# A change to a kernel

A Trainium2 kernel in raw Bass. Each change is traced through the code before it is run; then its result is given, and at the end why.

## The inputs

From the reference program:

~~~python
D_MODEL = 1024
BATCH = 1
SEQ = 256
DEPTH = 2
HG_HEADS = 4
HG_DK = 128
HG_DV = 128
HG_WIDTH = HG_HEADS * HG_DV
HG_CHUNK = 64
DA_HEADS = 4
DA_HEAD_DIM = 64
DA_V_DIM = 2 * DA_HEAD_DIM
DA_WIDTH = DA_HEADS * DA_V_DIM
Q_BLOCK = 128
D_FF = 2816
N_EXPERTS = 8
TOP_K = 2
D_FF_EXPERT = 3584
N_DENSE = (DEPTH + 1) // 2
N_MOE = DEPTH // 2
ADA_CHUNKS = 6
EPS = 1e-6
IN_SIZES = (HG_HEADS * HG_DK, HG_HEADS * HG_DK, HG_WIDTH, HG_WIDTH,
            DA_HEADS * 2 * DA_HEAD_DIM, DA_HEADS * 2 * DA_HEAD_DIM, DA_WIDTH,
            D_MODEL, D_MODEL)
D_IN = sum(IN_SIZES)
MLA_HEADS = 8
MLA_NOPE_DIM = 64
MLA_ROPE_DIM = 32
MLA_V_DIM = 64
MLA_Q_RANK = 384
MLA_KV_RANK = 256
MLA_QK_DIM = MLA_NOPE_DIM + MLA_ROPE_DIM
MOBA_HEADS = 8
MOBA_HEAD_DIM = 64
MOBA_WIDTH = MOBA_HEADS * MOBA_HEAD_DIM
MOBA_BLOCK = 256
MOBA_TOPK = 3
MOBA_Q_CHUNK = 16
CONV_CH = 512
CONV_WIDTH = 31
FFN_CONV_WIDTH = 3
ATTN_Q_BLOCK = 128
ROPE_THETA = 10000.0
NORM_EPS = 1e-6
N_BRANCH = 3
def setup_inputs(seed=0):
    out = dict(first_inputs(seed))
    for name, value in second_inputs(seed + 1).items():
        if name != "x":
            out[name + "_2"] = value
    return out
def setup_inputs(seed=0):
    import zlib
    import numpy as np
    out = dict(_drawn_inputs(seed))
    spreads = {}
    factors = {'hgrn_norm_g': 4.047,
     'da_qnorm_g': 4.707,
     'da_knorm_g': 4.013,
     'da_subln_g': 4.055,
     'b_mod_2': 3.053,
     'mix_norm_g_2': 6.86,
     'mla_q_norm_g_2': 8.0,
     'mla_kv_norm_g_2': 8.0,
     'mla_qn_nope_g_2': 8.0,
     'mla_qn_rope_g_2': 8.0,
     'mla_kn_nope_g_2': 8.0,
     'mla_kn_rope_g_2': 8.0,
     'moba_qn_g_2': 8.0,
     'moba_kn_g_2': 8.0,
     'conv_dw_b_2': 8.0,
     'conv_ln_g_2': 8.0,
     'conv_ln_b_2': 8.0,
     'b_conv_pw2_2': 8.0,
     'ffn_norm_g_2': 3.091,
     'ffn_dw_b_2': 7.153}
    for name, (base, spread) in spreads.items():
        noise = np.random.default_rng([zlib.crc32(name.encode()), seed]).standard_normal(out[name].shape)
        drawn = base * np.exp(spread * noise) if base else spread * noise
        out[name] = __import__('jax').numpy.asarray(drawn.astype(out[name].dtype))
    for name, factor in factors.items():
        out[name] = (out[name] * factor).astype(out[name].dtype)
    return out
~~~

## The kernel

This version passes the check below. Parts that the changes do not touch are left out, as marked.

~~~python
from contextlib import ExitStack
import math
import numpy as np
import concourse.bass as bass
from concourse import mybir
ALU = mybir.AluOpType
ACT = mybir.ActivationFunctionType
F32 = mybir.dt.float32
I32 = mybir.dt.int32
AX = mybir.AxisListType
P = 128
T = 256
# ... lines 13 to 16 left out
FF_U = D_FF // 256
# ... lines 18 to 21 left out
EXPERT_CHUNKS = FE_U + DOWN_K
FE_S = FE_U // 2
PAIR_CHUNKS = 2 * EXPERT_CHUNKS
PAIRS = EXPERTS // 2
CONV_W = 31
RING = 4
SLOT = 4096
MODS = 3
EARLY_MODS = 24
ROUND_RING = 6
GBANKS = 3
NEG = -1.0e30
LEVELS = (1, 2, 4, 8, 16, 32, 64)
LAM_INIT = [0.8 - 0.6 * math.exp(-0.3 * l) for l in range(2)]
def column_map():
    at, n = {}, 0
    def put(name, width):
        nonlocal n
        at[name] = (n, width)
        n += width
    put("c1", 8)
    put("quarters", 1)
    put("c2", 8)
    for l in range(2):
        for name, width in (("mix_g", 8), ("ffn_g", 8), ("lb", 4), ("hg_g", 1), ("qn_g", 1), ("kn_g", 1), ("lam", 4),
                            ("sub_g", 1), ("mod_b", 48)):
            put(f"a{l}_{name}", width)
    put("router", 64)
    for l in range(2):
        for name, width in (("mix_g", 8), ("ffn_g", 8), ("mod_b", 48), ("ql_g", 3), ("kl_g", 2), ("qn_g", 1),
                            ("qr_g", 1), ("kn_g", 1), ("kr_g", 1), ("bq_g", 1), ("bk_g", 1), ("dw_w", 4 * CONV_W),
                            ("dw_b", 4), ("ln_g", 4), ("ln_b", 4), ("pw_b", 8), ("fw", 132), ("fb", 44)):
            put(f"b{l}_{name}", width)
    return at, n
def constant_map():
    at, n = {}, 0
    def put(name, width):
        nonlocal n
        at[name] = (n, width)
        n += width
    for name, width in (("ident", 128), ("ones", 256), ("blk64", 128), ("blk32", 128), ("rot64", 128),
                        ("rot32", 128), ("mask", 256), ("levels", 128 * len(LEVELS)), ("alibi", 4 * 256),
                        ("before", 64), ("earlier", 128), ("slots", 128), ("slots64", 128), ("width", 8), ("rank", 8), ("freq64", 1), ("freq32", 1)):
        put(name, width)
    return at, n
def constants():
    at, n = constant_map()
    c = np.zeros((P, n), np.float32)
    p, f = np.arange(P)[:, None], np.arange(P)[None, :]
    def put(name, value):
        o, w = at[name]
        c[:, o:o + w] = value
    put("ident", p == f)
    put("ones", 1.0)
    put("blk64", p // 64 == f // 64)
    put("blk32", p // 32 == f // 32)
    for w in (64, 32):
        h = w // 2
        same = p // w == f // w
        put(f"rot{w}", np.where(same & (p == f + h), -1.0, 0.0) + np.where(same & (p == f - h), 1.0, 0.0))
    dist = (P + p - np.arange(T)[None, :]).astype(np.float32)
    put("mask", np.where(dist < 0, NEG, 0.0))
    put("levels", np.concatenate([(p // (2 * s) == f // (2 * s)) & (p % (2 * s) < s) & (f % (2 * s) >= s)
                                  for s in LEVELS], 1))
    put("alibi", np.concatenate([np.where(dist < 0, NEG, -np.float32(8.0 * 2.0 ** (-8.0 * (h + 1) / 4)) * dist)
                                 for h in range(4)], 1))
    e, j = np.arange(8)[:, None], np.arange(8)[None, :]
    put("earlier", p < f)
    put("slots", np.arange(P, dtype=np.float32)[None, :])
    put("slots64", np.arange(P, dtype=np.float32)[None, :] % 64)
    put("rank", (np.arange(8) // 2 + 4 * (np.arange(8) % 2)).astype(np.float32)[None, :])
    put("width", np.where(np.arange(8) % 2, 64.0, np.where(np.arange(8), 96.0, 128.0)).astype(np.float32)[None, :])
    put("before", (j < e).astype(np.float32).reshape(1, 64))
    for name, w in (("freq64", 64), ("freq32", 32)):
        inv = (1.0 / (np.float32(10000.0) ** (np.arange(0, w, 2, dtype=np.float32) / np.float32(w)))).astype(np.float32)
        put(name, inv[np.arange(P) % (w // 2)][:, None])
    return c
LV = (0,) + LEVELS + (128,)
PHASES = ("n_sq", "n_sum", "n_fin", "n_turn", "n_rope", "h_prep", "h_span", "h_mul", "h_mm", "h_post", "h_out",
          "a_load", "a_soft", "a_weigh", "a_turn", "a_out", "a_copy", "lam_in", "lam_sum", "lam_out", "c_sub", "logits",
# ... lines 102 to 108 stand in the diff
    def chunk(name, idx, width):
        c = dict(id=(name,) + tuple(idx), n=state["chunk"], slot=state["chunk"] % RING, name=name, idx=idx, width=width)
        state["chunk"] += 1
        return c
    def unit(parts, rhs, evac, load, free, mode="F", tile=0, ready=(), after=()):
        u = dict(kind="unit", g=state["bank"], bank=state["bank"] % 2, parts=parts, rhs=rhs, evac=evac,
                 load=load, free=free, mode=mode, tile=tile, ready=ready, after=after)
        state["bank"] += 1
        return u
    def side(kind, **kw):
        s = {"kind": kind, "s": state["side"], "needs": [], **kw}
        state["side"] += 1
        return s
    def fence():
        state["fence"] += 1
        return dict(kind="fence", n=state["fence"])
    def adas(layer, lo, hi):
        out = []
        for a in range(lo, hi):
            out.append(dict(kind="ada", n=state["ada"], layer=layer, a=a))
            state["ada"] += 1
        return out
    def f_units(name, idx, kt, cols, rhs, evacs, ready=()):
        c = chunk(name, idx, kt * cols)
        n = len(evacs)
        return [unit([(c, kt, cols, 256 * j, 0)], rhs, evacs[j], [c] if j == 0 else [], [c] if j == n - 1 else [],
                     ready=ready) for j in range(n)]
    def t_units(c, kt, cols, col, rhs, evacs, load, ready=()):
        return [unit([(c, kt, cols, col, 0)], rhs, evacs[t], load if t == 0 else [], [c] if t == 1 else [], mode="T",
                     tile=t, ready=ready) for t in range(2)]
    def merge(units, sides, lead=0, every=1):
        out, i, n = [], 0, -1
        for u in units:
            out.append(u)
            n += u["kind"] == "unit"
            if u["kind"] == "unit" and n >= lead and (n - lead) % every == 0 and i < len(sides):
                out.append(sides[i])
                i += 1
        return out + sides[i:]
    def spread(items, extra):
        out, i, n = [], 0, 0
        units = sum(it["kind"] == "unit" for it in items)
        for it in items:
            out.append(it)
            if it["kind"] == "unit":
                n += 1
                while i * units < n * len(extra):
                    out.append(extra[i])
                    i += 1
        return out
    def between(items, extra):
        out, i = [], 0
        for n, it in enumerate(items):
            out.append(it)
            while i * len(items) < (n + 1) * len(extra) and i < len(extra):
                out.append(extra[i])
                i += 1
        return out
    def ph(kind, **kw):
        return dict(kind=kind, **kw)
    def small_norm(tag, src, nt, gain, inv, bank, tmp, total=False, mat="ones", const=1.0, post=None, need=(),
                   sum_after=(), y_after=(), col0=0, turn=None, turn_after=(), fin_after=()):
        return dict(tag=tag, src=src, nt=nt, gain=gain, inv=inv, bank=bank, room=tmp[0], sq=tmp[1], y=tmp[2], total=total, mat=mat,
                    const=const, post=post, need=list(need), sum_after=list(sum_after), y_after=list(y_after),
                    col0=col0, turn=turn, turn_after=list(turn_after), fin_after=list(fin_after))
    def lane(tag, what, v, Q, K, scale, bank, last, sm, tmp, need, vneed):
        return dict(tag=tag, what=what, v=v, Q=Q, K=K, scale=scale, bank=bank, last=last, sm=sm, tmp=tmp,
                    need=list(need), vneed=list(vneed), tiles=[(i, q) for i in range(4) for q in range(2)])
    def step(ln, k):
        pe = []
        if 0 <= k - 2 < 8:
            pe.append(ph("a_out", ln=ln, k=k - 2))
        if 0 <= k - 1 < 8:
            pe.append(ph("a_turn", ln=ln, k=k - 1))
        if k < 8:
            pe.append(ph("a_load", ln=ln, k=k))
        return pe
    def fin(ln, k):
        return [ph("a_soft", ln=ln, k=k), ] if k < 8 else []
    def give(ln, k):
# ... lines 189 to 191 left out
    def score(units, slots, tail=()):
        out = []
        for i, u in enumerate(units):
            out.append(u)
            out.extend(slots.get(i, []))
        assert all(i < len(units) for i in slots), sorted(slots)
# ... lines 198 to 203 left out
    def s_unit(S, parts, rhs, evac, load, free, pair=0):
        u = unit(parts, rhs, evac, load, free, mode="S")
        u.update(bank=(ff_bank(), ff_bank()), S=S, mix=state["mixed"], pair=pair, sums=u["g"] - pair, room=0, read=None)
# ... lines 207 to 211 left out
    def glu_units(S, name, pre, nu, evacs, halves):
        out = h_units(chunk(name, pre + (0,), SLOT), DK, "h", halves)
        for u in out:
            u["bank"] = ff_bank()
        out[1]["half_bank"] = out[0]["bank"]
        readers = []
        for i in range(1, nu):
            c = chunk(name, pre + (i,), SLOT)
            ea, eb = evacs(i)
            parts = [[(c, DK, 512, col, 0)] for col in (0, 256)]
            if i in UP_MIXED[S]:
                pair = [s_unit(S, parts[0], "h", ea, [c], [])]
                pair.append(s_unit(S, parts[1], "h", eb, [], [c], pair=1))
                n = UP_MIXED[S].index(i)
                for u in pair:
                    u.update(room=n % 2)
                if n >= 2:
                    pair[0]["read"] = readers[n - 2]
                readers.append(pair[1]["g"])
                if n == 0:
                    out.insert(-1, ph("t_mix", S=S, rhs="h"))
                out.insert(-1, ph("w_mix", unit=pair[0]))
                out += pair
            else:
                out.append(unit(parts[0], "h", ea, [c], []))
                out[-1]["bank"] = ff_bank()
                out.append(unit(parts[1], "h", eb, [], [c]))
                out[-1]["bank"] = ff_bank()
        return out
    def down_units(S, name, pre, kt, rhs, evacs, before, split):
        out, half = [], kt // 2
        for i in range(4):
            cs = [chunk(name, pre + (i, k), half * 256) for k in range(2)]
            parts = [(cs[0], half, 256, 0, 0), (cs[1], half, 256, 0, half)]
            if i in DOWN_MIXED[S]:
                out.append(s_unit(S, parts, rhs, evacs(i), cs, cs))
                if i > DOWN_MIXED[S][0]:
                    out[-1]["read"] = out[-2]["g"]
            elif i < 3 or not split:
                out.append(unit(parts, rhs, evacs(i), cs, cs))
                out[-1]["bank"] = ff_bank()
            else:
                out += [unit(parts, rhs, evacs(i), cs if u == 0 else [], cs if u == 1 else [], mode="H", tile=u)
                        for u in range(2)]
                for u in out[-2:]:
                    u["bank"] = ff_bank()
        out[0]["kready"] = {kt - 2 - 2 * i: ("hid", before - 2 * i) for i in range(4)}
        return out
    def mixes(S, downs, slots):
        for n, i in enumerate(DOWN_MIXED[S]):
            at = slots.setdefault(i - 1 if n else -1, [])
            at[0:0] = [ph("w_mix", unit=downs[i])] if n else [ph("t_mix", S=S, rhs="hid"), ph("w_mix", unit=downs[i])]
    def out_units(name, l, layer, last):
        c = chunk(name, (l, 0), SLOT)
        out = [unit([(c, DK, 512, 256 * j, 0)], "h", evac("resid", layer, 16, 2 * j), [c] if j == 0 else [],
                    [c] if j == 1 else []) for j in range(2)]
        out += h_units(chunk(name, (l, 1), SLOT), DK, "h", [evac("resid", layer, 16, 4)] * 2)
        out[0]["kready"] = {2 * u: ("y", last[u]["g"]) for u in range(4)}
        return out
    def leave(S, whole, split, cut, slots, at, layer, gain, shift, room):
        sq = lambda lo, hi, half, need: ph("x_sq", S=S, lo=lo, hi=hi, half=half, need=need, room=room)
        sums = lambda lo, hi, half: ph("x_sum", S=S, lo=lo, hi=hi, half=half, room=room)
        def rest(half):
            return [ph("x_fin", S=S, half=half, room=room), ph("x_mul", S=S, half=half, room=room, after=[]),
                    ph("x_aff", S=S, half=half, layer=layer, shift=shift)]
        if cut == 6:
            slots.setdefault(0, []).append(ph("tables"))
        early = [("evac", u["g"]) for u in whole]
        slots.setdefault(at, []).extend([ph("acol", S=S, layer=layer, gain=gain, scale=shift + 8),
                                         sq(0, cut, 0, early), sq(0, cut, 1, early)] +
                                        [ph("x_add", S=S, lo=0, hi=cut, half=half, room=room) for half in range(2)])
        slots.setdefault(at + 1, []).extend([sums(0, cut, 0), sums(0, cut, 1),
                                             sq(cut, 8, 0, [("evac", split[0]["g"])]),
                                             ph("x_add", S=S, lo=cut, hi=8, half=0, room=room)])
        split[1]["mid"] = {(12 if cut == 4 else 9): [sums(cut, 8, 0)]}
        read = rest(0)
        read[1]["after"] = [("unit", split[0]["g"])]
        slots[at + 1].extend(read)
        slots.setdefault(at + 2, []).extend([sq(cut, 8, 1, [("evac", split[1]["g"])]),
                                             ph("x_add", S=S, lo=cut, hi=8, half=1, room=room)])
        read = rest(1)
        read[1]["after"] = [("unit", split[1]["g"])]
        slots[at + 2].extend(read)
        return {(12 if cut == 4 else 9): [sums(cut, 8, 1)]}
    def enter(S, units, mid):
        for half in range(2):
            units[half]["kready"] = {k: ("h", S, half, k) for k in range(DK)}
        if mid:
            units[0]["mid"] = mid
    def whole_norm(S, layer, gain, shift, room, need):
        out = [ph("acol", S=S, layer=layer, gain=gain, scale=shift + 8)]
        out += [ph("x_sq", S=S, lo=0, hi=8, half=half, need=need, room=room) for half in range(2)] + [ph("tables")]
        for half in range(2):
            out += [ph("x_sum", S=S, lo=0, hi=8, half=half, room=room), ph("x_fin", S=S, half=half, room=room),
                    ph("x_mul", S=S, half=half, room=room, after=[]),
                    ph("x_aff", S=S, half=half, layer=layer, shift=shift)]
        return out
    plan.append(side("start", needs=[]))
    def first_mod(i):
        return dict(kind="first_mod", i=i, load=[chunk("first_mods", (i,), SLOT)])
    begin = whole_norm("a0m", 0, "a0_mix_g", 0, "a", [])
    pick = lambda kind: [it for it in begin if it["kind"] == kind]
    plan += [first_mod(0), first_mod(1)] + pick("x_sq") + pick("tables")
    plan += [ph("mod_cols", i=0)] + pick("x_sum") + [ph("mod_cols", i=1)]
    for half in range(2):
        plan += [pick("x_fin")[half], pick("x_mul")[half]]
    plan += [first_mod(2), first_mod(3), ph("mod_cols", i=2), ph("mod_cols", i=3)] + pick("acol") + pick("x_aff")
    mid = None
    for l in range(2):
        pre = f"a{l}"
        w, A = "w_in1", f"a{l}"
        z = h_units(chunk(w, (l, 1), SLOT), DK, "h", [evac("act", "Copy", "z", 0) for u in range(2)])
        enter(f"a{l}m", z, mid)
        dq = f_units(w, (l, 4), DK, 512, "h", [evac("act", "Copy", "dq", u) for u in range(2)])
        dk = f_units(w, (l, 5), DK, 512, "h", [evac("act", "Copy", "dk", u) for u in range(2)])
        q = f_units(w, (l, 0), DK, 512, "h", [evac("act", "Copy", "q", u) for u in range(2)])
        cd = chunk(w, (l, 6), SLOT)
        dv = t_units(cd, DK, 512, 0, "h", [evac("act", "Copy", "dv", u) for u in range(2)], [cd])
        cv = chunk(w, (l, 2), SLOT)
        v = t_units(cv, DK, 512, 0, "h", [evac("act", "Copy", "v", u) for u in range(2)], [cv])
        hg = f_units(w, (l, 3), DK, 512, "h", [evac("act", "Copy", "hg", u) for u in range(2)])
        gates = []
        for i in range(4):
            gates += f_units(w, (l, 7 + i), DK, 512, "h",
                             [evac("act", "Copy", "ga" if i < 2 else "gb", 2 * (i % 2) + u) for u in range(2)])
        gates[-1]["open"] = ("ga", "gb")
        gone = gates[-1]["g"]
        def landed(units):
            return [("evac", u["g"]) for u in units]
        n_z = small_norm(A + "z", "z", 4, f"{pre}_hg_g", 1.0 / 128, 0, ("hb", 0, 2048), post=("mul", "hg"),
                         need=[("h_out", A)] + landed(hg), sum_after=[("h_out", A)])
        n_dq = small_norm(A + "dq", "dq", 4, f"{pre}_qn_g", 1.0 / 64, 2, ("tmp", 0, 1024), mat="blk64",
                          need=landed(dq))
        n_dk = small_norm(A + "dk", "dk", 4, f"{pre}_kn_g", 1.0 / 64, 2, ("tmp", 0, 1024), mat="blk64",
                          need=landed(dk) + [("n_done", A + "dq")], sum_after=[("n_done", A + "dq")],
                          y_after=[("n_done", A + "dq")])
        ln = lane(A, "diff", "dv", "dq", "dk", 64 ** -0.5, 2, 4, 20, ("soft", 0),
                  [("n_done", A + "dq"), ("n_done", A + "dk")], landed(dv))
        n_do = small_norm(A + "do", "dq", 4, f"{pre}_sub_g", 1.0 / 128, 2, ("tmp", 0, 1024),
                          const=1.0 - LAM_INIT[l], need=[("a_copy", A, 7)],
                          sum_after=[("a_copy", A, 7)])
        pa = f_units("w_pa", (l,), 4, 1024, "z", [evac("gate", "ga", u, 0) for u in range(4)],
                     ready=[("n_done", A + "z")])
        pa[0]["after"] = [("gates_open", gone, "ga")]
        pb = f_units("w_pb", (l,), 4, 1024, "dq", [evac("gate", "gb", u, 1) for u in range(4)],
                     ready=[("n_done", A + "do")])
        pb[0]["after"] = [("gates_open", gone, "gb")]
        o = out_units("w_o1", l, l, pb)
        slots = {i: [] for i in range(34)}
        lam = dict(l=l, tag=A)
        slots[0] += [ph("lam_in", **lam)]
        slots[1] += [ph("h_prep", l=l, tag=A, need=landed(z))]
        if l == 0:
            slots[2] += [ph("consts")]
        slots[2] += [ph("lam_sum", **lam)]
        slots[3] += [ph("lam_out", **lam), ph("n_sq", nm=n_dq)]
        slots[4] += [ph("n_sum", nm=n_dq), ph("n_fin", nm=n_dq)]
        slots[5] += [ph("n_sq", nm=n_dk), ph("h_span", tag=A, i=1)]
        slots[6] += [ph("n_sum", nm=n_dk), ph("n_fin", nm=n_dk)]
        slots[7] += [ph("h_mul", tag=A, i=1, need=landed(q)), ph("h_span", tag=A, i=2)]
        for k in range(10):
            at = slots[8 + k]
            if k < 9:
                at += [ph("h_mm", tag=A, i=k, need=landed(q))]
            at += step(ln, k) + fin(ln, k)
            if k < 9:
                at += [ph("h_post", tag=A, i=k)]
            if 2 <= k + 1 < 9:
# ... lines 380 to 386 left out
        if l == 0:
            rest = adas(0, 16, 40)
            at = (3, 4, 4, 5, 6, 6, 7, 8, 10, 12, 14, 16) + tuple(range(18, 30))
# ... lines 390 to 392 left out
        for j, it in zip(at, rest):
            slots[j].append(it)
        assert len(at) == len(rest)
        mid = leave(f"a{l}f", o[:2], o[2:], 4, slots, 31, l, f"{pre}_ffn_g", 24, "a")
        if l == 0:
            plan.extend(score(z + dq + dk + q + dv + v + hg + gates + pa + pb + o, slots))
            items = glu_units("a0f", "f13", (), FF_U, lambda i: (evac("glu_a", i), evac("glu_b", i)),
                              [evac("glu_h")] * 2)
            enter("a0f", items, mid)
            last = items[-1]["g"]
            plan.extend(spread(items, adas(0, 40, 48) + adas(1, 0, 28)))
            downs = down_units("a0f", "f2", (), 22, "hid", lambda i: evac("resid", l, 40, 2 * i), last, True)
            slots = {0: adas(1, 28, 32), 1: adas(1, 32, 36)}
            mixes("a0f", downs, slots)
            mid = leave("a1m", downs[:3], downs[3:], 6, slots, 2, 1, "a1_mix_g", 0, "a")
            plan.extend(slots.pop(-1, []))
            plan.extend(score(downs, slots))
        else:
            slots[33] += [ph("logits")] + [items for n in sorted(mid) for items in mid[n]]
# ... lines 412 to 415 left out
            mid = None
    for l in range(2):
        pre, L = f"b{l}", 2 + l
        w, B = "w_in2", f"b{l}"
        def landed(units):
            return [("evac", u["g"]) for u in units]
        lat = h_units(chunk(w, (l, 0), SLOT), DK, "h", [evac("act", "Copy", "lat", 0) for u in range(2)])
        enter(f"b{l}m", lat, mid)
# ... lines 424 to 480 left out
        units = lat + ca + cg + mq + mk + mv + uq + kn + va + gates + m_out + pw + l_out + o
        slots = {i: [] for i in range(len(units))}
# ... lines 483 to 490 left out
        mv[0]["mid"] = {4: [ph("n_sum", nm=n_mk), ph("n_turn", nm=n_mq)]}
# ... lines 492 to 499 left out
        l_at = tuple(range(22, 32))
# ... lines 501 to 513 left out
        for j, it in zip((2, 3, 4, 5) + tuple(22 + 22 * j // (len(rest) - 4) for j in range(len(rest) - 4)), rest):
# ... lines 515 to 520 left out
        mid = leave(f"b{l}f", o[:2], o[2:], 4, slots, len(units) - 3, L, f"{pre}_ffn_g", 24, "b")
        plan.extend(score(units, slots))
        items = glu_units(f"b{l}f", "up", (l,), FF_U, lambda i: (evac("fir_a", l, i), evac("fir_b", l, i)),
                          [evac("fir_h", l, 0)] * 2)
        enter(f"b{l}f", items, mid)
        last = items[-1]["g"]
        plan.extend(spread(items, adas(3, 0, 16) if l == 0 else []))
# ... lines 528 to 532 left out
        if l == 0:
            mid = leave("b1m", downs[:3], downs[3:], 6, slots, 2, 3, "b1_mix_g", 0, "b")
        plan.extend(slots.pop(-1, []))
        plan.extend(score(downs, slots))
    plan.append(dict(kind="end", stores=[u["g"] for u in downs]))
    mixed = [it for it in plan if it["kind"] == "unit" and it["mode"] == "S"]
    for n, it in enumerate(mixed):
# ... lines 540 to 563 left out
    def now(self):
        return self.book.count.get(self.name, 0)
# ... lines 566 to 571 left out
    def now(self):
        return self.n * self.book.whole.get(self.name, 1) + self.book.count.get(self.name, 0)
# ... lines 574 to 603 left out
def build(nc, arrays, out, book, ccols, ccons):
# ... lines 605 to 608 left out
    with ExitStack() as ctx:
# ... lines 610 to 612 left out
        hT = sb("hT", [P, 8, T])
# ... lines 614 to 752 left out
        def turn_of(S):
            return ("a0m", "a0f", "a1m", "a1f", "b0m", "b0f", "b1m", "b1f").index(S)
# ... lines 755 to 795 left out
        vector_done, rows_loaded = sem("vector_done"), sem("rows_loaded")
# ... lines 797 to 800 left out
        done = {"PE": tensor_done, "ACT": scalar_done, "DVE": vector_done}
# ... lines 802 to 807 left out
        before, after = (plan[:cut[0]], plan[cut[0] + 1:]) if cut else (plan, [])
# ... lines 809 to 871 left out
        def _(pe):
# ... lines 873 to 888 left out
            def unit(it):
# ... lines 890 to 913 left out
                elif it["mode"] == "H":
                    half, mid, count = it["tile"], it.get("mid", {}), 0
                    for j in range(it["parts"][0][2] // P):
                        n = 0
                        for c, kt, width, col0, k0 in it["parts"]:
                            pe.wait_ge(slot_loaded[c["slot"]], w.at("loaded", c["n"]))
                            wt = ring[:, c["slot"], 0:kt * width].rearrange("p (k n) -> p k n", n=width)
                            for k in range(kt):
                                for ready in mid.get(count, ()):
# ... lines 923 to 929 left out
                else:
# ... lines 931 to 933 left out
                    for k in range(kt):
                        for item in it.get("mid", {}).get(k, ()):
# ... lines 936 to 938 left out
                last.then_inc(tensor_done, w.step(("unit", g), *[("used", c["n"]) for c in it["free"]]))
# ... lines 940 to 970 left out
                product(two, 2, sum4, b22).then_inc(tensor_done, w.step(("unit", g), *[("used", c["n"]) for c in it["free"]]))
# ... lines 972 to 1342 left out
                    act.wait_ge(tensor_done, w.at("unit", g))
# ... lines 1344 to 1358 left out
                    act.wait_ge(tensor_done, w.at("unit", g))
# ... lines 1360 to 1367 left out
                    act.wait_ge(tensor_done, w.at("unit", g))
# ... lines 1369 to 1371 left out
                    act.wait_ge(tensor_done, w.at("unit", g))
# ... lines 1373 to 1383 left out
                    act.wait_ge(tensor_done, w.at("unit", g))
# ... lines 1385 to 1389 left out
                    act.wait_ge(tensor_done, w.at("unit", g))
# ... lines 1391 to 1544 left out
                        x_fin(it)
                    elif kind == "x_aff":
                        x_aff(it)
                    elif kind == "n_sq":
                        n_sq(it["nm"])
                    elif kind == "n_fin":
                        n_fin(it["nm"])
                    elif kind == "h_prep":
                        h_prep(it)
                    elif kind == "h_span":
                        need(("h_span", it["tag"], it["i"]))
                        A(R["e"], R["e"], ACT.Exp).then_inc(scalar_done, w.step(("h_exp", it["tag"], it["i"])))
                    elif kind == "h_out":
                        need(("h_out_sums", it["tag"]))
                        A(R["z"], psum[:, GBANKS:GBANKS + 2, :].rearrange("p b (a t) -> p (b a) t", t=T),
                          ACT.Copy).then_inc(scalar_done, w.step(("h_out", it["tag"])))
                    elif kind == "a_turn":
                        a_turn(it["ln"], it["k"])
                    elif kind == "a_soft":
                        a_soft(it["ln"], it["k"])
                    elif kind == "lam_out":
                        need(("lam_sum", it["tag"]))
                        A(small[:, 2:4], sbank(-1)[:, 0:2], ACT.Exp).then_inc(scalar_done, w.step(("lam_exps", it["tag"])))
                    elif kind == "tables":
                        log_exp()
                    elif kind == "consts":
                        act.wait_ge(inputs_loaded, w.at("inputs"))
                        A(c_rows[:, :], c_rows[:, :], ACT.Silu).then_inc(scalar_done, w.step(("silu_rows", 0)))
                        A(second_rows, second_rows, ACT.Silu).then_inc(scalar_done, w.step(("silu_second",)))
                        log_exp()
                    elif kind == "rope_tables":
                        for j, name in enumerate(("64", "32")):
                            need(("angle", j))
                            A(R["sin" + name], R["cos" + name], ACT.Sin).then_inc(scalar_done, w.step(("sin", j)))
                            A(R["cos" + name], R["cos" + name], ACT.Sin, scale=0.5).then_inc(scalar_done, w.step(("half", j)))
                        log_exp()
                    elif kind in PHASES:
                        pass
                    else:
                        if kind == "start":
                            act.wait_ge(columns_loaded, w.at("columns"))
                            A(act_c[:, :, :], col("c1", 0, 8).unsqueeze(2).to_broadcast([P, 8, 32]), ACT.Silu).then_inc(
                                scalar_done, w.step(("silu_c",)))
                            act.wait_ge(x_loaded, 16)
                        elif kind == "router":
                            router(it)
                            continue
                        w.mark("side", it["s"], w.name)
            run(before)
            if after:
                act.wait_ge(vector_done, w.at("passes"))
                n_passes = act.value_load(passes[0:1, 0:1], min_val=1, max_val=3)
                with act.Fori(0, n_passes) as p:
                    r = Rounds("ACT", book, p)
                    for q in range(PAIRS):
                        pair(r, q)
                    act.wait_ge(tensor_round, r.all_of("PE"))
                    act.wait_ge(vector_round, r.all_of("DVE"))
            run(after)
        @block.vector
        def _(dve):
            w = Count("DVE", book)
            def begin(it):
                if it["s"]:
                    dve.wait_ge(vector_done, w.at("side", it["s"] - 1, "DVE"))
                    dve.wait_ge(tensor_done, w.at("side", it["s"] - 1, "PE"))
                    dve.wait_ge(scalar_done, w.at("side", it["s"] - 1, "ACT"))
                for key in it["needs"]:
                    dve.wait_ge(done[w.by(*key)], w.at(*key))
            def fence(it):
                w.mark("fence", it["n"], "DVE")
                dve.wait_ge(tensor_done, w.at("fence", it["n"], "PE"))
                dve.wait_ge(scalar_done, w.at("fence", it["n"], "ACT"))
            def need(*keys):
                for key in keys:
                    dve.wait_ge(done[w.by(*key)], w.at(*key))
            V = nc.vector
            def t_mix(it):
                S, rhs = it["S"], it["rhs"]
                b11, b12, b21, b22 = four(rhs)
# ... lines 1625 to 1632 stand in the diff
                V.tensor_tensor(t2, b22, t1, ALU.subtract).then_inc(vector_done, w.step())
                dve.wait_ge(vector_done, w.now())
                V.tensor_tensor(t4, b21, t2, ALU.subtract).then_inc(vector_done, w.step(("t_mix", S, rhs)))
            waiting = []
            def fir_rest(it):
                (kind, l, i), g = it["evac"], it["g"]
                b = 4 * (i % 2) + (2 if kind == "fir_b" else 0)
                need(("fir_0", g))
                for tap in (1, 0):
                    dve.wait_ge(vector_done, w.now())
                    d = 2 - tap
                    for j in range(2):
                        tile = (0 if kind == "fir_a" else 22) + 2 * i + j
                        o = R["fir"][:, b + j, d:T]
                        V.scalar_tensor_tensor(out=o, in0=R["raw"][:, 2 * (it["mix"] % 2) + j, 0:T - d],
                                               scalar=col(f"b{l}_fw", tap * 44 + tile), in1=o, op0=ALU.mult,
                                               op1=ALU.add).then_inc(vector_done, w.step(("fir_sum", g)))
                if kind == "fir_b":
                    need(("fir_silu", g))
                    dve.wait_ge(vector_done, w.now())
                    a = 4 * (i % 2)
                    V.tensor_tensor(R["hid"][:, 2 * i:2 * i + 2, :], R["fir"][:, a:a + 2, :], R["fir"][:, a + 2:a + 4, :],
                                    ALU.mult).then_inc(vector_done, w.step(("fir_used", g + 2), ("fir_used", g + 1), ("hid", g)))
            def mixed_unit(it):
                e, g, (one, two) = it["evac"], it["g"], it["bank"]
                if e[0] == "glu_a":
                    out = R["silu"][:, 2 * (e[1] % 2):2 * (e[1] % 2) + 2, :]
                elif e[0] == "glu_b":
                    out = R["hid"][:, 2 * e[1]:2 * e[1] + 2, :]
                else:
                    out = R["raw"][:, 2 * (it["mix"] % 2):2 * (it["mix"] % 2) + 2, :]
                out = out.rearrange("p a t -> p (a t)").rearrange("p (b n) -> p b n", n=P)
                need(("first", g))
                V.tensor_tensor(out[:, 0:2, :], firsts[it["mix"] % 2].unsqueeze(1).to_broadcast([P, 2, P]),
                                hbank(one)[:, 1:3, :], ALU.add).then_inc(vector_done, w.step(("evac_one", g)))
                need(("unit", g))
                dve.wait_ge(vector_done, w.now())
                V.tensor_tensor(sums, out[:, 1:2, :].to_broadcast([P, 2, P]), hbank(two)[:, 0:2, :], ALU.add).then_inc(
                    vector_done, w.step())
                dve.wait_ge(vector_done, w.now())
                V.tensor_tensor(out[:, 1:3, :], sums, hbank(two)[:, 2:4, :], ALU.add).then_inc(vector_done, w.step())
                V.tensor_tensor(out[:, 3, :], sums[:, 1, :], hbank(two)[:, 0, :], ALU.add).then_inc(
                    vector_done, w.step(("evac", g)))
                if e[0] == "glu_b":
                    i = e[1]
                    need(("glu_a", g - 1))
                    dve.wait_ge(vector_done, w.now())
                    hid = R["hid"][:, 2 * i:2 * i + 2, :]
                    V.tensor_tensor(hid, hid, R["silu"][:, 2 * (i % 2):2 * (i % 2) + 2, :], ALU.mult).then_inc(
                        vector_done, w.step(("hid", g)))
                elif e[0] in ("fir_a", "fir_b"):
                    if e[0] == "fir_a":
                        waiting.append(it)
                    else:
                        fir_rest(waiting.pop())
                        fir_rest(it)
                elif e[0] == "resid":
                    _, layer, at, t0 = e
                    dve.wait_ge(vector_done, w.now())
                    for j in range(2):
                        x = R["x"][:, t0 + j, :]
                        V.scalar_tensor_tensor(out=x, in0=out[:, 2 * j:2 * j + 2, :].rearrange("p b n -> p (b n)"),
                                               scalar=ada[:, layer % 2, at + t0 + j:at + t0 + j + 1], in1=x, op0=ALU.mult,
                                               op1=ALU.add).then_inc(vector_done, w.step(("evac", g)))
            def unit(it):
                e, g = it["evac"], it["g"]
                kind = e[0]
                if it["mode"] == "S":
                    mixed_unit(it)
                    return
                if kind in ("act", "glu_a"):
                    return
                if kind == "conv_in":
                    if e[1] == "Sigmoid":
                        u = e[2]
                        dve.wait_ge(scalar_done, w.at("evac", g))
                        cu = R["cu"][:, 2 * u:2 * u + 2, CONV_W - 1:PADT]
                        V.tensor_tensor(cu, cu, R["conv_gate"][:, 2 * u:2 * u + 2, :], ALU.mult).then_inc(vector_done, w.step(("conv_gate_used", g)))
                        w.mark("evac_all", g)
                    return
# ... lines 1713 to 1759 left out
                dve.wait_ge(tensor_done, w.at("unit", g))
# ... lines 1761 to 1802 left out
            def acol_of(it):
                S = it["S"]
                n = turn_of(S)
                if n >= 2:
                    S2 = ("a0m", "a0f", "a1m", "a1f", "b0m", "b0f", "b1m", "b1f")[n - 2]
# ... lines 1808 to 2025 left out
            def router(it):
# ... lines 2027 to 2031 left out
                L, E = logits.rearrange("p (t e) -> p t e", t=2), exps.rearrange("p (t e) -> p t e", t=2)
# ... lines 2033 to 2306 left out
                    dve.wait_ge(tensor_round, r.all_of("PE"))
# ... lines 2308 to 2330 left out
def lay_out(i):
# ... lines 2332 to 2417 left out
    return {k: np.ascontiguousarray(v) for k, v in a.items()}
def program(bacc, shapes, book):
    nc = bacc.Bacc("TRN2", target_bir_lowering=False, num_devices=1)
    aps = {k: nc.dram_tensor("in_" + k, s, d, kind="ExternalInput").ap() for k, (s, d) in shapes.items()}
# ... lines 2422 to 2424 left out
def kernel(**inputs):
    import concourse.bacc as bacc
    from concourse.bass_utils import run_bass_kernel_spmd
    arrays = lay_out({k: np.asarray(v) for k, v in inputs.items()})
    shapes = {k: (v.shape, mybir.dt.from_np(v.dtype)) for k, v in arrays.items()}
# ... lines 2430 to 2433 left out
    r = run_bass_kernel_spmd(nc, [{"in_" + k: v for k, v in arrays.items()}], core_ids=[0])
    y = r.results[0]["xT_out"]
    return np.ascontiguousarray(y.transpose(2, 1, 0).reshape(1, T, D))
~~~

## The check

Each version is built for the chip and then run in the instruction-level simulator with its race detector on. The run must end, and the outputs must be finite and agree with the reference within bounds. A version can fail by a data race, a semaphore race, a deadlock, NaN or inf, wrong values, a read of memory that it has not written, or a refusal by the build. The simulator fills memory that was never written with NaN and refuses most reads of bytes that still belong to an earlier tile. The race detector takes semaphore waits and drains, with what follows from them, as order. Queue order serves between TensorE's matmuls and transposes, except in the row-tile case below; on another engine it does not order a compute instruction's write after an earlier compute instruction's read, whatever the distance. It also counts as data races, when nothing orders them, two engines on one PSUM bank and 32-partition quadrant, reads included; two matmuls from different row tiles of one tiling mode into one bank and quadrant; and two Pool instructions in which different Q7 cores both read or both write the same 16 partitions, the cores being counted from each operand's start partition. A wait on an engine's compute instruction covers its earlier compute instructions. Most reads of SBUF or PSUM bytes last written under another tensor's name are refused, padding included.

## Change 1, to the kernel above

~~~diff
--- before.py
+++ after.py
@@ -102,7 +102,7 @@
           "rope_tables", "tables", "consts", "mod_cols", "acol", "x_sq", "x_sum", "x_fin", "x_mul", "x_aff", "x_add",
           "n_add", "c_add", "t_mix", "w_mix")
 FF_BANKS = (0, 1, 2, 5, 6, 7)
-UP_MIXED = {"a0f": tuple(range(2, 11)), "b0f": tuple(range(2, 11)), "b1f": tuple(range(2, 11))}
+UP_MIXED = {"a0f": tuple(range(1, 11)), "b0f": tuple(range(1, 11)), "b1f": tuple(range(1, 11))}
 DOWN_MIXED = {"a0f": (1, 2), "b0f": (1, 2), "b1f": (1, 2)}
 def make_plan():
     plan, state = [], {"chunk": 0, "bank": 0, "side": 0, "ada": 0, "fence": 0, "ff": 0, "mixed": 0}
@@ -1625,8 +1625,7 @@
                 t1, t2, t3, t4 = TOKENS[S[0], rhs]
                 if rhs == "h":
                     need(("h", S, 0, 3), ("h", S, 1, 3), ("h", S, 1, 7))
-                else:
-                    dve.wait_ge(vector_done, w.now())
+                dve.wait_ge(vector_done, w.now())
                 V.tensor_tensor(t1, b12, b11, ALU.subtract).then_inc(vector_done, w.step())
                 V.tensor_tensor(t3, b22, b12, ALU.subtract).then_inc(vector_done, w.step())
                 dve.wait_ge(vector_done, w.now() - 1)
~~~

### Trace

1. The diff, hunk by hunk.
 - `UP_MIXED`: the three tuples grow from `range(2, 11)` to `range(1, 11)`, so chunk i=1 of each up stage becomes an S pair. This touches `ff_bank()` draws, `room`, `readers`, `mix`, and where `glu_units` inserts `t_mix` and `w_mix`.
 - `t_mix` on DVE: `dve.wait_ge(vector_done, w.now())` now also runs for rhs "h". It touches `vector_done` only.

2. Counts. D_FF is 2816, so `FF_U` is 11 and i runs 1..10. Mixed trips n are now 0..9 instead of 0..8. Rooms are 0,1,0,...,1; the i=10 pair uses room 1 and i=9 uses room 0. `pair[0]["read"] = readers[n - 2]` gives i=3 (n=2) the second unit of i=1, and i=10 (n=9) the second unit of i=8. Each names the previous user of the same room, so up-stage room reuse closes. S units per stage go from 18+2 to 20+2, both even, so if `mixed` steps once per unit, `mix % 2` still starts even; its increment is in a left-out line.

3. Banks. The up stage draws 2+10·4=42 banks instead of 2+2+9·4=40. Over the six `FF_BANKS` this shifts later units' banks. The bank-release waits are in left-out lines, so nothing is concluded here.

4. The added DVE wait. Can it hang? `w.now()` counts increments of DVE instructions already issued ahead of it, and none of them waits on `t_mix`. It ends. It covers any pending DVE write that `t_mix` reads, and the `need(("h", S, 0, 3), ("h", S, 1, 3), ("h", S, 1, 7))` stays. DVE's reads of h are ordered.

5. Insertion, by hand. `out = h_units(...)` gives the two half units, h0 and h1 (two `halves` evacs; `out[1]["half_bank"]` is set).
 - Before: i=1 appended two plain units, out = [h0, h1, u1a, u1b]. At i=2 `out.insert(-1, ph("t_mix", ...))` gave [h0, h1, u1a, t_mix, w_mix, u1b, ...].
 - After: i=1 is in the tuple with n=0 while out = [h0, h1]. `out.insert(-1, ...)` twice gives [h0, t_mix, w_mix, h1], then the pair. A middle trip such as i=5 (n=4) inserts only `w_mix` before the preceding pair's second unit, and so does the last, i=10.
 Does any caller index this list by position?

6. Yes: `enter("a0f", items, mid)`, and the same for `b0f` and `b1f`. Its body is `for half in range(2): units[half]["kready"] = {k: ("h", S, half, k) for k in range(DK)}`. `units[0]` is h0, correct. `units[1]` is now the `t_mix` phase dict. The second set of waits lands on a phase, and h1 receives no `kready`. No KeyError arises in `enter`, since a dict takes the new key. `out_units` also makes H units without visible `kready`, so absence is an accepted state of that mode.

7. Does something else make h1 wait for half 1 of h? The half-1 values come from `x_aff` with half=1, at the end of `leave`'s slots. That chain depends on the `x_sum` returned as `mid`, which `units[0]["mid"]` places inside h0, on PE at count 12. So `x_sum` for half 1 executes on PE midway through h0; `x_fin`, `x_mul` and `x_aff` for half 1 must follow on other engines. PE goes on through h0's remaining matmuls to h1. The printed H loop waits on `slot_loaded`, a weight wait, and on `mid` items, of which h1 has none. h1's weights come from h0's chunk, already loaded.

8. Could `t_mix` or `w_mix`, now ahead of h1 in the plan, hold PE? `t_mix` waits for h on DVE, but a DVE wait does not stop PE; the engines have independent instruction streams that meet only at semaphores, as the Trainium skill's architecture page states. PE's handling of `w_mix` is left out; mixing weights for the S pair gives h1's ordinary weights no reason to wait. The pair's waits come after h1. An evacuation wait for h1's bank concerns an older user, not these h writes.

9. Consequence: h1's matmuls read half 1 of h while `x_aff` may still be writing it, with no semaphore between. hT was written in the earlier stage, so the bytes are old data rather than unwritten ones. The race detector meets this unordered read and write in a0f, ahead of any comparison of values.

10. Weighing. The lost `kready` on h1 follows from printed list positions and recurs in all three stages; shifted banks are only possible trouble. The forecast is a data race on half 1 of h in the first up stage, with wrong values as the lesser alternative were the detector not to stop first.

Verdict before the run: it fails with a data race (chance of passing: 5 in 100).

### Result

The version failed with a data race.

~~~text
RaceCondition: Single-core race (core 0)
READ(hT) without proper synchronization with prior op WRITE(hT) which is DVE instruction #267, but this READ is only synchronized with DVE instructions through #263.
Prior Instruction I-19168 : DVE TensorTensor wait:S[tensor_done]>=86 out=[dt.float32@hT_set+128:[[2048, 128], [256, 4], [1, 128]]] in=[dt.float32@xT_set+128:[[2048, 128], [256, 4], [1, 128]], dt.float32@work_set+13568:[[23168, 128], [0, 4], [1, 128]]] op=AluOpType.mult  update:S[vector_done]++1
Current Instruction I-2639 :  PE Matmult wait:S[slot3_loaded]>=80 out=[dt.float32@psum_set+512:[[4096, 128], [1, 128]]] in=[dt.float32@hT_set+128:[[2048, 128], [1, 128]], dt.float32@ring_set+12288:[[16384, 128], [1, 128]]] start_tensor_calc=True stop_tensor_calc=False tile_size=(128, 128) tile_position=(0, 0) 
~~~

## Trying a fix

Step 6 found it. The PE Matmult opens h1's sum with `hT_set+128`, half 1 of tile 0, synchronized only through DVE #263, while DVE #267 writes half 1 of four tiles. Inserting the first mix phases after h1 keeps `units[1]` a unit and repairs all three stages.

~~~diff
--- before.py
+++ after.py
@@ -229,7 +229,8 @@
                     pair[0]["read"] = readers[n - 2]
                 readers.append(pair[1]["g"])
-                if n == 0:
-                    out.insert(-1, ph("t_mix", S=S, rhs="h"))
-                out.insert(-1, ph("w_mix", unit=pair[0]))
+                mixing = [ph("t_mix", S=S, rhs="h")] if n == 0 else []
+                mixing.append(ph("w_mix", unit=pair[0]))
+                at = len(out) if i == 1 else -1
+                out[at:at] = mixing
                 out += pair
             else:
~~~

The list becomes h0, h1, `t_mix`, `w_mix`, then the first pair, so `enter` gives h1 its waits for half 1. Both mixes still come before the pair that uses them, and nothing in h1 depends on them. Later trips keep their places. The remaining risk is a second fault: the earlier first mix or the shifted banks may meet a missing release wait in the left-out lines. That is possible, yet passing is likelier. Chance of passing: 77 in 100.

The patched version passed the check.

The run confirms that the race is gone and that the list order [h0, h1, `t_mix`, `w_mix`, pair] passes, in the simulator; the patched version was not run on a chip. The patch cures the fault. It gives up placing the first mixes ahead of h1 in the plan, and keeps every added pair. `enter` still indexes by position and could select units by kind. The added DVE wait was not tested alone. The lines that turn `kready` into waits on PE are left out, so the step from `enter` to a wait in h1 is inferred; the message and the patched run agree with it.

## Why change 1 failed

The rule that decides the case is that separate engines are ordered only through semaphores; the Trainium skill's architecture page states it and calls unsynced access to the same memory a real hazard. Before the change, i=1 was plain, so the first `insert(-1, ...)` came after both half units and `units[1]` was the right entry. A chip could read stale hT; not run.

The trace in hindsight. The forecast was right, and by the real cause. Steps 5 and 6 decided it, and step 7 carried it to PE reading half 1 of h unordered. The counts of bank draws, pairs and rooms in steps 2 and 3 hold.

Step 9 named `x_aff` as the pending writer; the message names a DVE multiply on hT, likely `x_mul`, an earlier link of the chain that step 7 lists. The message does not name the stage. Steps 3 and 8 rested on left-out lines, and step 2 on an assumed `mix` counter. The patched version keeps the shifted banks and the added DVE wait, and it passed with both in the simulator.

To carry over. When a loop bound moves the first trip of an `insert(-1, ...)`, rebuild the list by hand for that trip and check every caller that indexes it by position, since a wait attached to the wrong entry disappears without an error.
